# A change to a kernel

A Trainium2 kernel in raw Bass for eight cores. Each change is traced through the code before it is run; then its result is given, and at the end why.

## The inputs

From the reference program:

~~~python
D_MODEL = 1024
BATCH = 16
SEQ = 2048
DEPTH = 1
DEC_BATCH = 32
DEC_SEQ = 32
PAST_LEN = 2048
CHUNK = 64
D_LRU = D_MODEL
N_LRU_HEADS = 16
LRU_BLOCK = D_LRU // N_LRU_HEADS
LRU_C = 8.0
CONV_W = 4
POOL_WINDOWS = (2, 4, 8, 16)
N_POOL_GROUPS = len(POOL_WINDOWS)
D_POOL = D_MODEL // 2
POOL_GROUP = D_POOL // N_POOL_GROUPS
POOL_OUT_GROUP = D_MODEL // N_POOL_GROUPS
POOL_STATE = max(POOL_WINDOWS) - 1
D_PLE = 256
EPS = 1e-6
SPLITS = (D_LRU, 2 * D_LRU, 2 * D_LRU + D_POOL, 2 * D_LRU + D_POOL + D_MODEL,
          2 * D_LRU + D_POOL + 2 * D_MODEL)
IN_COLS = 2 * D_LRU + D_POOL + 3 * D_MODEL
kernel_name = "hybrid_rglru_pool_streaming_step"
def setup_inputs(seed: int = 0) -> dict:
    key = jax.random.key(seed)
    ks = jax.random.split(key, 32)
    f32 = jnp.float32
    nrm = lambda k, shape, s: jax.random.normal(k, shape, f32) * s
    a0 = jax.random.uniform(ks[13], (DEPTH, D_LRU), f32, 0.9, 0.999)
    s = a0 ** (1.0 / LRU_C)
    lru_lambda = jnp.log(s) - jnp.log1p(-s)
    return {
        "x_prompt": nrm(ks[0], (BATCH, SEQ, D_MODEL), 1.0),
        "x_sample": nrm(ks[1], (DEC_BATCH, DEC_SEQ, D_MODEL), 1.0),
        "p_prompt": nrm(ks[2], (DEPTH, BATCH, SEQ, D_PLE), 1.0),
        "p_sample": nrm(ks[3], (DEPTH, DEC_BATCH, DEC_SEQ, D_PLE), 1.0),
        "state_conv": nrm(ks[4], (DEPTH, DEC_BATCH, CONV_W - 1, D_LRU), 1.0),
        "state_lru": nrm(ks[5], (DEPTH, DEC_BATCH, D_LRU), 0.5),
        "state_pool": nrm(ks[6], (DEPTH, DEC_BATCH, POOL_STATE, D_POOL), 1.0),
        "norm_mix": 1.0 + nrm(ks[7], (DEPTH, D_MODEL), 0.05),
        "w_in": nrm(ks[8], (DEPTH, D_MODEL, IN_COLS), D_MODEL ** -0.5),
        "conv_w": nrm(ks[9], (DEPTH, CONV_W, D_LRU), CONV_W ** -0.5),
        "conv_b": nrm(ks[10], (DEPTH, D_LRU), 0.02),
        "w_rg_a": nrm(ks[11], (DEPTH, N_LRU_HEADS, LRU_BLOCK, LRU_BLOCK), LRU_BLOCK ** -0.5),
        "b_rg_a": nrm(ks[12], (DEPTH, D_LRU), 0.02),
        "w_rg_i": nrm(ks[14], (DEPTH, N_LRU_HEADS, LRU_BLOCK, LRU_BLOCK), LRU_BLOCK ** -0.5),
        "b_rg_i": nrm(ks[15], (DEPTH, D_LRU), 0.02),
        "lru_lambda": lru_lambda,
        "w_pool": nrm(ks[16], (DEPTH, N_POOL_GROUPS, POOL_GROUP, POOL_OUT_GROUP), POOL_GROUP ** -0.5),
        "b_pool": nrm(ks[17], (DEPTH, N_POOL_GROUPS, POOL_OUT_GROUP), 0.02),
        "pool_scale": 1.0 + nrm(ks[18], (DEPTH, D_MODEL), 0.1),
        "w_out": nrm(ks[19], (DEPTH, D_MODEL, D_MODEL), D_MODEL ** -0.5),
        "norm_ple": 1.0 + nrm(ks[20], (DEPTH, D_MODEL), 0.05),
        "w_ple_gate": nrm(ks[21], (DEPTH, D_MODEL, D_MODEL), D_MODEL ** -0.5),
        "w_ple": nrm(ks[22], (DEPTH, D_PLE, D_MODEL), D_PLE ** -0.5),
        "final_norm": 1.0 + nrm(ks[23], (D_MODEL,), 0.05),
    }
~~~

## The kernel

This version passes the check below. Parts that the changes do not touch are left out, as marked.

~~~python
import numpy as np
from contextlib import ExitStack
import concourse.bass as bass
import concourse.mybir as mybir
from concourse.bass_utils import run_bass_kernel_spmd
F32 = mybir.dt.float32
BF16 = mybir.dt.bfloat16
AF = mybir.ActivationFunctionType
ALU = mybir.AluOpType
NCORES = 8
EPS = 1e-6
D = 1024
IN_COLS = 5632
NM = IN_COLS // 128
RING_N = 10
NSTAGE = 6
LOOK = 7
SAMPLE = 8
G2, CW, CB, BA, BI, LAM, BP, PSC = 8, 16, 48, 56, 64, 72, 80, 88
HBA, HBI, CL, HCL, BPS = 0, 8, 16, 24, 32
EVEN = dict(halo=-0.5618, xl=0.0, copy=0.0597, save=0.5928, gl=0.1655, conv=0.1166, ml=0.2069, tgl=0.2685,
            tml=0.4572, sml=0.6266, gates=1.2168, tri=1.33, exp=2.321, ti=1.5711, min=2.3304, sqrt=2.5586,
# ... lines 23 to 25 left out
ODD = dict(halo=-0.2559, xl=0.0, copy=0.0412, save=1.1518, gl=0.0998, conv=0.2148, ml=0.2853, tgl=0.1658,
# ... lines 27 to 30 left out
OUT = dict(pb=0.68, o=0.5518, cadd=0.6414, cast=0.8392, csq=1.0673, crs=1.3206, t=1.273, pgm=2.29, th=2.4607,
           f=2.4914, gate=2.5127, res=2.52, ysq=3.0178, yrs=3.1065, fin=3.4123, store=3.7054)
L_STEPS = (("halo", "pool"), ("xl", "pe"), ("copy", "act"), ("save", "pool"), ("gl", "pe"), ("conv", "dve"),
           ("ml", "pe"), ("tgl", "act"), ("tml", "act"), ("sml", "dve"), ("xcb", "act"), ("gates", "pe"),
           ("tri", "act"), ("exp", "act"), ("ti", "dve"), ("min", "dve"), ("a2", "act"), ("sqrt", "act"),
           ("scan", "dve"), ("out", "pool"))
Q1_STEPS = (("xphalo", "pool"), ("xp", "pe"), ("xpcopy", "act"), ("win", "dve"), ("psave", "pool"), ("pl", "dve"))
Q2_STEPS = (("gp", "pe"), ("mp", "pe"), ("tgp", "act"), ("pg", "pe"), ("tmp", "act"), ("smp", "dve"),
            ("spg", "dve"), ("add", "pool"))
ENGINES = ("pe", "act", "dve", "pool", "sp")
TWO_BANKS = ("gates", "o", "pgm", "f", "wp", "sc")
EMPTIES = {("act", "copy"): ("xl",), ("act", "tgl"): ("gl",), ("act", "tml"): ("ml",), ("act", "tri"): ("gates",),
           ("act", "xpcopy"): ("xp",), ("act", "tgp"): ("gp",), ("act", "tmp"): ("mp",), ("dve", "spg"): ("pg",),
           ("dve", "cadd"): ("o",), ("act", "th"): ("pgm",), ("dve", "gate"): ("f",), ("act", "acp"): ("atr",),
           ("act", "stcp"): ("st",), ("dve", "cv"): ("cv",), ("dve", "wp"): ("wp",), ("dve", "sc"): ("sc",)}
W_COL = dict(xl=0, gl=8, ml=28, xp=16, gp=20, mp=36)
def ntiles(S):
    return 1 if S == SAMPLE else 4
A_TILES = [(S, j) for S in range(9) for j in range(ntiles(S))]
A_ORDER = list(range(16)) + [32] + list(range(16, 32))
NAT = len(A_TILES)
def base(S):
    return 20 + 8 * (S - 2)
def l_slot(S, c):
    if S == SAMPLE:
        return base(3 + c // 2) + c
    return 2 * c + S if S < 2 else base(S) + c
def q1_slot(S, g):
    if S == SAMPLE:
        return base(3 + g) + 2 * g + 1
    return 4 * g + S if S < 2 else base(S) + 2 * g + 1
def q2_slot(S, c):
    if S == SAMPLE:
        return base(3 + c // 2) + c + 2
    return 2 * c + 2 + S if S < 2 else base(S) + c + 2
def host(S, c, per=2):
    return 3 + c // per if S == SAMPLE else 0 if S < 2 else S
def plan():
    ev = []
    def at(tau, eng, step, it=0):
        ev.append((tau, len(ev), eng, step, it))
    for S in range(9):
        late = 0.003 if S == SAMPLE else 0.0
        for c in range(8):
            t = l_slot(S, c)
            F = ODD if t % 2 else EVEN
            for step, eng in L_STEPS:
                at(t + F[step] + late, eng, step, (S, c))
            t = q2_slot(S, c)
            F = ODD if t % 2 else EVEN
            for step, eng in Q2_STEPS:
                at(t + F[step] + late, eng, step, (S, c))
        for g in range(4):
            t = q1_slot(S, g)
            F = ODD if t % 2 else EVEN
            for step, eng in Q1_STEPS:
                at(t + F["win" if step == "psave" else step] + late, eng, step, (S, g))
    def a_tile(k, t2, sq, sc):
        i = A_ORDER.index(k)
        at(sq, "act", "asq", k)
# ... lines 91 to 109 left out
    for S in range(3, 8):
        for j, d in enumerate((-6, -4, -2, -1)):
            t2 = base(S) + d
            F = ODD if t2 % 2 else EVEN
# ... lines 114 to 125 left out
        for step, eng in (("pb", "pool"), ("o", "pe"), ("cadd", "dve"), ("cast", "dve"), ("csq", "act"), ("crs", "dve"),
                          ("t", "sp"), ("pgm", "pe"), ("th", "act"), ("f", "pe"), ("gate", "dve"),
                          ("res", "dve" if pi >= 29 else "pool"), ("ysq", "act"), ("yrs", "dve"), ("fin", "dve"),
                          ("store", "sp")):
# ... lines 130 to 134 left out
    for S, t in ((3, base(3) + 10.45), (7, base(7) + 12.0773), (SAMPLE, base(6) + 11.31)):
# ... lines 136 to 160 left out
    for tau, _, eng, step, it in ev:
        if step in W_COL:
# ... lines 163 to 171 left out
    def load(tau):
        nonlocal n_load, seq
        if n_load < NM and n_load < n + NSTAGE:
            at2.append((tau, 10 ** 6 + seq, "sp", "wload", n_load))
            n_load += 1
            seq += 1
# ... lines 178 to 206 left out
        _, _, eng, step, it = what
# ... lines 208 to 219 left out
    order = {e: [] for e in ENGINES}
# ... lines 221 to 226 left out
    for tau, _, eng, step, it in ev:
# ... lines 228 to 236 left out
    return order, fetch, index, last, [k for k, _ in c_order], banks
def c_buf(pi):
    return ("x", pi - 29) if 29 <= pi < 32 else ("r", pi % 3)
def build_program(stop=None):
    nc = bass.Bass("TRN2", target_bir_lowering=False)
    es = ExitStack()
    def din(name, shape, dt=F32):
        return nc.dram_tensor(name, shape, dt, kind="ExternalInput").ap()
    def dout(name, shape):
        return nc.dram_tensor(name, shape, F32, kind="ExternalOutput").ap()
# ... lines 247 to 278 left out
    d_wsc = nc.dram_tensor("win_bf16", [NM, 128, 1024], BF16, kind="Internal").ap()
    def sb(name, shape, dt=F32):
        return es.enter_context(nc.sbuf_tensor(name, shape, dt))[:]
    WOUT = sb("wout", [128, 8 * 1024], BF16)
    WPG = sb("wpg", [128, 8 * 1024], BF16)
    WPE = sb("wpe", [128, 2 * 1024], BF16)
    WA = sb("wa", [128, 8 * 128], BF16)
    WI = sb("wi", [128, 8 * 128], BF16)
    WPOOL = sb("wpool", [128, 4 * 256], BF16)
    G3 = sb("g3bc", [128, 1024])
    G1BC = sb("g1bc", [128, 1024])
    IDF = sb("identf", [128, 128])
    IDB = sb("identb", [128, 128], BF16)
    CV = sb("cvec", [128, 96])
    CV2 = sb("cvec2", [128, 40])
    INVC = sb("invc", [128, 4 * 16])
    NEGH = sb("negh", [128, 1])
    SC16 = sb("sc16", [128, 8 * 16])
    SP60 = sb("sp60", [128, 4 * 60])
    CONVH = [sb("convh%d" % c, [128, 3]) for c in range(8)]
    HST = [sb("hst%d" % c, [128, 1]) for c in range(8)]
    POOLH = [sb("poolh%d" % g, [128, 15]) for g in range(4)]
    STP = sb("stgp", [128, 92])
    STS = sb("stgs", [128, 4 * 92])
    XS = [sb("xs%d" % i, [128, 1024]) for i in range(3)]
    XRT = sb("xrt", [128, 4 * 1024])
    XR = [XRT[:, i * 1024:(i + 1) * 1024] for i in range(3)]
    TGC = XRT[:, 3072:4096]
    UB = [sb("ub%d" % i, [128, 1024], BF16) for i in range(2)]
    U2 = [sb("u2_%d" % i, [128, 1024], BF16) for i in range(2)]
    JUNK = sb("junk", [128, 1024], BF16)
    UT = [sb("ut%d" % i, [128, 8 * 512], BF16) for i in range(2)]
    MG = [sb("mg%d" % i, [128, 8 * 512], BF16) for i in range(2)]
    UTS = sb("uts", [128, 8 * 128], BF16)
    MGS = sb("mgs", [128, 8 * 128], BF16)
    RING = [sb("wr%d" % i, [128, 1024], BF16) for i in range(RING_N)]
    WKT = sb("wk", [128, 14 * 512])
    WKTS = sb("wks", [128, 12 * 128])
    XLW = [sb("xlw%d" % i, [128, 515]) for i in range(2)]
    XPW = sb("xpw", [128, 16 + 527])
    XLWS = sb("xlws", [128, 4 * 35])
    XPWS = sb("xpws", [128, 4 * 63])
    SA = sb("sa", [128, 543])
    SAS = sb("sas", [128, 4 * 63])
    XCB = [sb("xcb%d" % i, [128, 512], BF16) for i in range(2)]
    XCBS = [sb("xcbs%d" % i, [128, 128], BF16) for i in range(2)]
    PL = [sb("pl%d" % i, [128, 512], BF16) for i in range(2)]
    PLS = sb("pls", [128, 128], BF16)
    T16 = sb("t16", [128, 16])
    STA = [sb("sta%d" % i, [128, 4]) for i in range(5)]
    STC = [sb("stc%d" % i, [128, 4]) for i in range(5)]
    U2T = [sb("u2t%d" % i, [128, 8 * 128], BF16) for i in range(2)]
    P32 = [sb("p32_%d" % i, [128, 256]) for i in range(2)]
    PB = [sb("pb%d" % i, [128, 256], BF16) for i in range(2)]
    PT = [sb("pt%d" % i, [128, 256], BF16) for i in range(2)]
    ps_t = es.enter_context(nc.psum_tensor("psum", [128, 8 * 512], F32))
    PS = [ps_t[:, i * 512:(i + 1) * 512] for i in range(8)]
# ... lines 336 to 342 left out
    sc16_v = SC16.rearrange("p (c n) -> p c n", c=8)
    sp60_v = SP60.rearrange("p (g n) -> p g n", g=4)
    wpgf = WPG.bitcast(F32)
    WPGST = [wpgf[:, h * 1024:(h + 1) * 1024] for h in range(4)]
    WST = [WPGST[0], WPGST[1], XR[0], WPGST[2], WPGST[3], XR[1]]
    UST = [XR[2], TGC]
    mg0f = MG[0].bitcast(F32)
    MG0ST = [mg0f[:, h * 1024:(h + 1) * 1024] for h in range(2)]
    def ring(t, width, first, n):
        return [t[:, (first + i) * width:(first + i + 1) * width] for i in range(n)]
    ACC, TR, TI, AA, TM, TG = (ring(WKT, 512, f, n) for f, n in ((0, 2), (2, 2), (4, 2), (6, 2), (10, 3), (13, 1)))
    TG2, TM2 = (ring(WKT, 512, f, 1) for f in (8, 9))
    ACCS, TRS, TIS, AAS, TMS, TGS = (ring(WKTS, 128, f, n)
# ... lines 356 to 359 left out
    VS = TM[1]
    S1 = WKTS[:, 0:1024]
    S2 = UTS.bitcast(F32)
    order, fetch, index, last_use, c_tiles, banks = plan()
    rank = {}
    for eng in ENGINES:
        n = {}
        for step, it in order[eng]:
            n[step] = n.get(step, 0) + 1
            rank[step, it] = n[step]
    def R(step, *it):
        return rank[step, it if len(it) > 1 else it[0]]
    l_list = sorted(((S, c) for S in range(8) for c in range(8)), key=lambda v: l_slot(*v))
    q1_list = sorted(((S, g) for S in range(8) for g in range(4)), key=lambda v: q1_slot(*v))
    q2_list = sorted(((S, c) for S in range(8) for c in range(8)), key=lambda v: q2_slot(*v))
    def back(items, it, n):
        items = [(SAMPLE, i) for i in range(8)] if it[0] == SAMPLE else items
        i = items.index(it) - n
        return items[i] if i >= 0 else None
    def turn(items, it, n):
        return (it[1] if it[0] == SAMPLE else items.index(it)) % n
    names = ("warm g1row ones idf idb spread g1bc vs0 wgz negh xpz "
             "asq ars apow asc atr acp "
             "halo xl copy acc0 save gl conv ml tgl tml sml xcb gates tri exp ti min a2 sqrt mul scan hst out "
             "xphalo xp xpcopy win psave pl gp mp tgp pg tmp smp spg add "
             "pb o cadd cast csq crs cpow pgm th f gate resp resd ysq yrs ypow fin "
             "st stcp stst cv cvd cve cvf iota cvg inv wg wpmm wp scmm sc "
             "vecs wgld wpld scld g3 woutld wpeld wpg wcast_act wcast_dve").split()
    s = {n: es.enter_context(nc.semaphore(n)) for n in names}
    def slots(name, n):
        return [es.enter_context(nc.semaphore("%s%d" % (name, i))) for i in range(n)]
# ... lines 391 to 401 left out
    def xbuf(i):
        return XS[i] if i < 3 else MG0ST[i - 3] if i < 5 else (XR[2], TGC, X7)[i - 5] if i < 8 else XS[(i - 8) % 3]
    def xin(i):
        return (s_x[i], 16) if i < 8 else (s_x[(i - 8) % 3], 16 * (2 + (i - 8) // 3))
    def cbuf(pi):
        kind, b = c_buf(pi)
        return (XR if kind == "r" else XS)[b], (b if kind == "r" else 3 + b)
    c_load, y_store, n_cl = {}, {}, {}
    for step, it in order["sp"]:
        if step == "cload":
            b = cbuf(it)[1]
            n_cl[b] = n_cl.get(b, 0) + 1
            c_load[it] = y_store[it] = 16 * n_cl[b]
    def emptied(step, it, hf):
        if step == "xl":
            return s["acc0"], rank["copy", it]
        if step in ("gates", "o", "pgm", "f"):
            reader = dict(gates="tri", o="cadd", pgm="th", f="gate")[step]
            return s[reader], 2 * rank[reader, it] - 1 + hf
        if step in ("spread", "wp", "sc"):
            return s["g1bc" if step == "spread" else step], hf + 1
        reader = dict(atr="acp", gl="tgl", ml="tml", xp="xpcopy", gp="tgp", mp="tmp", pg="spg", st="stcp", cv="cv")[step]
        return s[reader], rank[reader, it]
    def bank(step, it, hf=0):
        return PS[banks[step, it, hf][0]]
    saved_at = {}
    n_save = [0] * RING_N
    for step, it in order["sp"]:
# ... lines 430 to 432 left out
    def chunk(step, it):
        n = index[host(it[0], it[1], 1 if step == "xp" else 2), W_COL[step] + it[1]]
        if n < NM:
            return n, s["wcast_act" if n % 2 else "wcast_dve"], n // 2 + 1
        r = n % RING_N
        return n, s_ring[r], 16 * ((n - r) // RING_N + 1 - (NM - 1 - r) // RING_N - 1)
    first_user = {}
    for step, it in order["pe"]:
        if step in W_COL:
            first_user.setdefault(chunk(step, it)[0], (step, it))
    def shape(S):
        return (4, 32, 128) if S == SAMPLE else (1, 512, 512)
    def seg(ap, S):
        return ap.rearrange("p (s l) -> p s l", s=shape(S)[0])
    def ut_of(S):
        return (UTS if S == SAMPLE else UT[S % 2]).rearrange("p (k n) -> p k n", k=8)
    def mg_of(S):
        return (MGS if S == SAMPLE else MG[S % 2]).rearrange("p (k n) -> p k n", k=8)
    def xlw_of(it):
        t = XLWS if it[0] == SAMPLE else XLW[l_slot(*it) % 2]
        return t.rearrange("p (s w) -> p s w", s=shape(it[0])[0])
    def xpw_of(S):
        t = XPWS if S == SAMPLE else XPW
        return t, t.rearrange("p (s w) -> p s w", s=shape(S)[0])[:, :, 16:]
    def sa_of(S):
        t = SAS if S == SAMPLE else SA
        return t, t.rearrange("p (s w) -> p s w", s=shape(S)[0])[:, :, 16:]
    def pl_of(it):
        return PLS if it[0] == SAMPLE else PL[turn(q1_list, it, 2)]
    def work(prompt, sample, items, it):
        t = sample if it[0] == SAMPLE else prompt
        return t[turn(items, it, len(t))][:, 0:shape(it[0])[2]]
    def acc_of(it):
        return work(ACC, ACCS, l_list, it)
    def tr_of(it):
        return work(TR, TRS, l_list, it)
    def ti_of(it):
        return work(TI, TIS, l_list, it)
    def aa_of(it):
        return work(AA, AAS, l_list, it)
    def tm_of(it):
        return work(TM, TMS, l_list, it)
    def tg_of(it):
        return work(TG, TGS, l_list, it)
    def xcb_of(it):
        return work(XCB, XCBS, l_list, it)
    def x_src(k):
        S, j = A_TILES[k]
        r = S * 512 + j * 128
        return d_xs[:, :] if S == SAMPLE else d_xp[r:r + 128, :]
    def p_src(k):
        S, j = A_TILES[k]
        r = S * 512 + j * 128
        return d_ps[:, :] if S == SAMPLE else d_pp[r:r + 128, :]
    def y_dst(k):
        S, j = A_TILES[k]
        r = S * 512 + j * 128
        return o_ys[:, :] if S == SAMPLE else o_yp[r:r + 128, :]
    def tg_tail(pi):
        return pi >= 29 and pi % 2 == 1
    def tgc_of(pi):
        return MG0ST[0] if tg_tail(pi) else TGC
    def res_done(pi):
        return (s["resd"], R("res", pi) - R("res", 29) + 1) if pi >= 29 else (s["resp"], R("res", pi))
    def firsts(S):
        return S in (0, 4)
    def lasts(S):
        return S in (3, 7, SAMPLE)
    def pe_program(pe):
        def take(step, it, hf=0):
            b, before = banks[step, it, hf]
            if before:
                pe.wait_ge(*emptied(*before))
            return PS[b]
        def project(step, it):
            S, c = it
            N = shape(S)[2]
            n, sem, val = chunk(step, it)
            b = take(step, it)
            ut_v = ut_of(S)
            wv = RING[n % RING_N].rearrange("p (k n) -> p k n", k=8)
            if first_user[n] == (step, it):
                pe.wait_ge(sem, val)
            for kc in range(8):
                mm = pe.matmul(b[:, 0:N], lhsT=wv[:, kc, :], rhs=ut_v[:, kc, :], start=(kc == 0), stop=(kc == 7))
            mm.then_inc(s[step], 1)
# ... lines 519 to 523 left out
        for step, it in order["pe"]:
# ... lines 525 to 544 left out
            elif step == "gates":
                S, c = it
                N = shape(S)[2]
# ... lines 548 to 553 left out
            elif step == "pg":
                S, c = it
                N = shape(S)[2]
# ... lines 557 to 589 left out
                    mm.then_inc(s["f"], 1)
            elif step == "st":
                S = it
                nseg = shape(S)[0]
                ST = STS if S == SAMPLE else STP
                pe.wait_ge(s["hst"], R("out", S, 7))
                pe.wait_ge(s["save"], R("save", S, 7))
                pe.wait_ge(s["psave"], R("psave", S, 3))
                b = take(step, it)
                for g in range(nseg):
                    mm = pe.transpose(out=b[0:92, g * 128:(g + 1) * 128], in_=ST[:, g * 92:(g + 1) * 92], identity=IDF)
                mm.then_inc(s["st"], 1)
            elif step == "cv":
                pe.wait_ge(s["idf"], 2)
# ... lines 604 to 623 left out
    def act_program(act):
        act.wait_ge(s["negh"], 1)
        act.activation(out=JUNK[:, 0:1], in_=NEGH, func=AF.Square).then_inc(s["warm"], 1)
        junk = s["warm"], 1
        for step, it in order["act"]:
# ... lines 629 to 637 left out
            elif step == "acp":
                S, j = A_TILES[it]
                act.wait_ge(s["atr"], R("atr", it))
                act.activation(out=ut_of(S)[:, :, j * 128:(j + 1) * 128],
                               in_=bank("atr", it).bitcast(BF16).rearrange("p (k n) -> p k n", k=8),
                               func=AF.Copy).then_inc(s["acp"], 1)
            elif step == "wcast":
                n = it
                act.wait_ge(s_wst[n % NSTAGE], 16 * (n // NSTAGE + 1))
                if n >= RING_N:
                    st, who = last_use[fetch[n - RING_N]]
                    act.wait_ge(s[st], rank[st, who])
                    act.wait_ge(s_save[n % RING_N], saved_at[n - RING_N])
                act.activation(out=RING[n % RING_N], in_=WST[n % NSTAGE], func=AF.Copy).then_inc(s["wcast_act"], 1)
            elif step == "copy":
                S, c = it
                nseg, L, N = shape(S)
                b = bank("xl", it)
                act.wait_ge(s["xl"], R("xl", S, c))
                if back(l_list, it, 2 if S != SAMPLE else 1):
                    was = back(l_list, it, 2 if S != SAMPLE else 1)
                    act.wait_ge(s["conv"], 3 * R("conv", *was))
                    act.wait_ge(s["save"], R("save", *was))
                act.activation(out=xlw_of(it)[:, :, 3:3 + L], in_=seg(b[:, 0:N], S), func=AF.Copy).then_inc(s["copy"], 1)
                if back(l_list, it, 2):
                    act.wait_ge(s["ti"], R("ti", *back(l_list, it, 2)))
                elif S == SAMPLE:
                    act.wait_ge(s["sc"], 2)
                else:
                    act.wait_ge(s["wg"], 2)
                act.wait_ge(s["cv"], 1)
                act.activation(out=acc_of(it), in_=b[:, 0:N], func=AF.Identity,
                               scale=CV[:, CW + 24 + c:CW + 25 + c],
                               bias=CV[:, CB + c:CB + c + 1]).then_inc(s["acc0"], 1)
            elif step == "xcb":
                act.wait_ge(s["conv"], 3 * R("conv", *it))
                if back(l_list, it, 2):
                    act.wait_ge(s["gates"], 2 * R("gates", *back(l_list, it, 2)))
                act.activation(out=xcb_of(it), in_=acc_of(it), func=AF.Copy).then_inc(s["xcb"], 1)
            elif step == "tgl":
                S, c = it
                act.wait_ge(s["gl"], R("gl", S, c))
                if back(l_list, it, 1):
                    act.wait_ge(s["sml"], R("sml", *back(l_list, it, 1)))
                if S == SAMPLE and c >= 3:
                    act.wait_ge(s["add"], R("add", S, c - 3))
                act.activation(out=tg_of(it), in_=bank("gl", it)[:, 0:shape(S)[2]], func=AF.Silu).then_inc(s["tgl"], 1)
            elif step == "tml":
                S, c = it
                act.wait_ge(s["ml"], R("ml", S, c))
                if back(l_list, it, 2 if S == SAMPLE else 3):
                    act.wait_ge(s["out"], R("out", *back(l_list, it, 2 if S == SAMPLE else 3)))
                elif S != SAMPLE:
                    act.wait_ge(s["cv"], 1)
                act.activation(out=tm_of(it), in_=bank("ml", it)[:, 0:shape(S)[2]], func=AF.Tanh,
                               scale=0.5).then_inc(s["tml"], 1)
            elif step == "tri":
                S, c = it
                N = shape(S)[2]
                act.wait_ge(s["gates"], 2 * R("gates", S, c) - 1)
                if back(l_list, it, 2):
                    act.wait_ge(s["mul"], R("scan", *back(l_list, it, 2)))
                    act.wait_ge(s["out"], R("out", *back(l_list, it, 2)))
                act.activation(out=tr_of(it), in_=bank("gates", it, 0)[:, 0:N], func=AF.Tanh, scale=0.5,
                               bias=CV2[:, HBA + c:HBA + c + 1]).then_inc(s["tri"], 1)
                act.wait_ge(s["gates"], 2 * R("gates", S, c))
                act.activation(out=ti_of(it), in_=bank("gates", it, 1)[:, 0:N], func=AF.Tanh, scale=0.5,
                               bias=CV2[:, HBI + c:HBI + c + 1]).then_inc(s["tri"], 1)
# ... lines 706 to 784 left out
            elif step == "stcp":
                S = it
                act.wait_ge(s["st"], R("st", S))
                act.wait_ge(s["pl"], R("pl", *{3: (4, 0), 7: (7, 3), SAMPLE: (7, 0)}[S]))
                if R("stcp", S) > 1:
                    act.wait_ge(s["stst"], 16 * states[S])
                n = shape(S)[0] * 128
                act.activation(out=SA[0:92, 0:n], in_=bank("st", S)[0:92, 0:n], func=AF.Copy).then_inc(s["stcp"], 1)
    n_scan = {}
    for step, it in order["dve"]:
        if step == "scan":
            n_scan[it] = (n_scan[last_scan] if n_scan else 0) + shape(it[0])[0]
            last_scan = it
    def scans(S, c):
        return n_scan[S, c]
    states, n = {}, 0
    for step, it in order["sp"]:
        if step == "stst":
            states[it] = n
            n += 3 * shape(it)[0]
    n_states = n
    def dve_program(dve):
        def rstd(st, eps):
            return dve.tensor_scalar(out=st[:, 2:3], in0=st[:, 0:1], scalar1=1.0 / D, scalar2=eps, op0=ALU.mult,
                                     op1=ALU.add)
        dve.wait_ge(s["idf"], 2)
        dve.tensor_copy(out=IDB, in_=IDF).then_inc(s["idb"], 1)
        for hf in range(2):
            dve.wait_ge(s["spread"], hf + 1)
            dve.tensor_copy(out=G1BC[:, hf * 512:(hf + 1) * 512], in_=bank("spread", 0, hf)).then_inc(s["g1bc"], 1)
        for step, it in order["dve"]:
            if step == "ars":
# ... lines 817 to 819 left out
            elif step == "asc":
# ... lines 821 to 827 left out
                dve.scalar_tensor_tensor(out=UB[i % 2], in0=xbuf(i), scalar=STA[i % 5][:, 1:2], in1=G1BC,
                                         op0=ALU.mult, op1=ALU.mult).then_inc(s["asc"], 1)
            elif step == "wcast":
                n = it
                dve.wait_ge(s_wst[n % NSTAGE], 16 * (n // NSTAGE + 1))
                if n >= RING_N:
                    st, who = last_use[fetch[n - RING_N]]
                    dve.wait_ge(s[st], rank[st, who])
                    dve.wait_ge(s_save[n % RING_N], saved_at[n - RING_N])
                dve.tensor_copy(out=RING[n % RING_N], in_=WST[n % NSTAGE]).then_inc(s["wcast_dve"], 1)
            elif step == "conv":
                S, c = it
                nseg, L, N = shape(S)
                xlw_v = xlw_of(it)
                acc_v = seg(acc_of(it), S)
                dve.wait_ge(s["halo"], R("halo", S, c))
                dve.wait_ge(s["acc0"], R("copy", S, c))
                for j in (1, 2, 3):
                    k = 3 - j
                    if j > 1:
                        dve.wait_ge(s["conv"], 3 * R("conv", S, c) - 4 + j)
                    dve.scalar_tensor_tensor(out=acc_v, in0=xlw_v[:, :, 3 - j:3 - j + L],
                                             scalar=CV[:, CW + k * 8 + c:CW + k * 8 + c + 1], in1=acc_v,
                                             op0=ALU.mult, op1=ALU.add).then_inc(s["conv"], 1)
            elif step == "sml":
                dve.wait_ge(s["tgl"], R("tgl", *it))
                dve.wait_ge(s["tml"], R("tml", *it))
                dve.scalar_tensor_tensor(out=tm_of(it), in0=tm_of(it), scalar=1.0, in1=tg_of(it), op0=ALU.add,
                                         op1=ALU.mult).then_inc(s["sml"], 1)
            elif step == "ti":
                dve.wait_ge(s["tri"], 2 * R("tri", *it))
                dve.wait_ge(s["xcb"], R("xcb", *it))
                dve.scalar_tensor_tensor(out=ti_of(it), in0=ti_of(it), scalar=1.0, in1=acc_of(it), op0=ALU.add,
                                         op1=ALU.mult).then_inc(s["ti"], 1)
            elif step == "min":
                dve.wait_ge(s["exp"], R("exp", *it))
                dve.tensor_scalar(out=aa_of(it), in0=aa_of(it), scalar1=1.0 - 2.0 ** -24, scalar2=None,
                                  op0=ALU.min).then_inc(s["min"], 1)
            elif step == "scan":
                S, c = it
                nseg, L, N = shape(S)
                ti, a2, aa = ti_of(it), tr_of(it), aa_of(it)
                dve.wait_ge(s["sqrt"], R("sqrt", S, c))
                dve.wait_ge(s["ti"], R("ti", S, c))
                if firsts(S):
                    dve.memset(a2[:, 0:1], 0.5).then_inc(s["inv"], 1)
                    dve.wait_ge(s["inv"], 6 + len([v for v in order["dve"][:order["dve"].index((step, it)) + 1]
                                                   if v[0] == "scan" and firsts(v[1][0])]))
                dve.tensor_tensor(out=ti, in0=ti, in1=a2, op=ALU.mult).then_inc(s["mul"], 1)
                dve.wait_ge(s["mul"], R("scan", S, c))
                if S != SAMPLE and not firsts(S):
                    dve.wait_ge(s["hst"], R("out", S - 1, c))
                for g in range(nseg):
                    init = 0.0 if firsts(S) else sc16_v[:, c, 12 + g:13 + g] if S == SAMPLE else HST[c]
# ... lines 882 to 884 left out
            elif step == "win":
                S, g = it
                nseg, L, N = shape(S)
                W = 15 + L
# ... lines 889 to 904 left out
            elif step == "pl":
                S, g = it
                nseg, L, N = shape(S)
                W = 15 + L
# ... lines 909 to 988 left out
            elif step == "cv2":
# ... lines 990 to 996 left out
                for g in range(4):
                    dve.tensor_scalar(out=invc_v[:, g, :], in0=invc_v[:, g, :], scalar1=float(2 ** (g + 1)),
                                      scalar2=None, op0=ALU.min).then_inc(s["inv"], 1)
                dve.wait_ge(s["inv"], 5)
                dve.reciprocal(out=INVC, in_=INVC).then_inc(s["inv"], 1)
# ... lines 1002 to 1005 left out
            elif step == "wp":
                for hf in range(2):
                    h = slice(hf * 512, (hf + 1) * 512)
                    dve.wait_ge(s["wpmm"], hf + 1)
                    dve.tensor_tensor(out=WPOOL[:, h], in0=WPA[:, h], in1=bank("wp", 0, hf),
                                      op=ALU.mult).then_inc(s["wp"], 1)
            elif step == "sc":
                dve.wait_ge(s["scmm"], 1)
                dve.tensor_copy(out=SC16, in_=bank("sc", 0, 0)[:, 0:128]).then_inc(s["sc"], 1)
                dve.wait_ge(s["scmm"], 2)
                dve.tensor_copy(out=SP60, in_=bank("sc", 0, 1)[:, 0:240]).then_inc(s["sc"], 1)
            elif step == "wpg":
                u = it
# ... lines 1019 to 1022 left out
                dve.tensor_scalar(out=wpg_v[:, u, :], in0=UST[u % 2], scalar1=CV[:, G2 + u:G2 + u + 1], scalar2=0.5,
                                  op0=ALU.mult, op1=ALU.mult).then_inc(s["wpg"], 1)
    def pool_program(pool):
        def rsqrt(st):
            return pool.tensor_tensor(out=st[:, 1:2], in0=st[:, 2:3], in1=NEGH, op=ALU.pow)
        pool.memset(P32[0][0:1, 0:128], 1.0).then_inc(s["ones"], 1)
        pool.memset(NEGH, -0.5).then_inc(s["negh"], 1)
        pool.memset(XPW[:, 0:16], 0.0).then_inc(s["xpz"], 1)
        pool.memset(XPWS.rearrange("p (s w) -> p s w", s=4)[:, :, 0:16], 0.0).then_inc(s["xpz"], 1)
        pool.memset(IDF, 1.0).then_inc(s["idf"], 1)
        pool.wait_ge(s["idf"], 1)
        pool.affine_select(out=IDF, in_=IDF, pattern=[[-1, 128]], compare_op=ALU.is_equal, fill=0.0, base=0,
                           channel_multiplier=1).then_inc(s["idf"], 1)
# ... lines 1036 to 1039 left out
        for step, it in order["pool"]:
            if step == "apow":
                i = A_ORDER.index(it)
                pool.wait_ge(s["ars"], R("ars", it))
                rsqrt(STA[i % 5]).then_inc(s["apow"], 1)
            elif step == "halo":
                S, c = it
                v = xlw_of(it)
                was = back(l_list, it, 1 if S == SAMPLE else 2)
                if was:
                    pool.wait_ge(s["conv"], 3 * R("conv", *was))
                if firsts(S):
                    pool.memset(v[:, :, 0:3], 0.0).then_inc(s["halo"], 1)
                elif S == SAMPLE:
                    pool.wait_ge(s["sc"], 1)
                    pool.tensor_copy(out=v[:, :, 0:3],
                                     in_=sc16_v[:, c, 0:12].rearrange("p (s r) -> p s r", r=3)).then_inc(s["halo"], 1)
                else:
                    pool.wait_ge(s["save"], R("save", S - 1, c))
                    pool.tensor_copy(out=v[:, :, 0:3], in_=CONVH[c].unsqueeze(1)).then_inc(s["halo"], 1)
            elif step == "save":
                S, c = it
                nseg, L, N = shape(S)
                v = xlw_of(it)
                pool.wait_ge(s["copy"], R("copy", S, c))
                if lasts(S):
                    if S == 7:
                        pool.wait_ge(s["st"], R("st", 3))
                    stv = (STS if S == SAMPLE else STP).rearrange("p (s n) -> p s n", s=nseg)
                    pool.tensor_copy(out=stv[:, :, 0:24].rearrange("p s (r c) -> p s r c", c=8)[:, :, :, c],
                                     in_=v[:, :, L:L + 3]).then_inc(s["save"], 1)
                else:
                    pool.wait_ge(s["halo"], R("halo", S, c))
                    pool.tensor_copy(out=CONVH[c].unsqueeze(1), in_=v[:, :, L:L + 3]).then_inc(s["save"], 1)
            elif step == "out":
                S, c = it
                nseg, L, N = shape(S)
                ti = ti_of(it)
                pool.wait_ge(s["scan"], scans(S, c))
                if lasts(S):
                    if S == 7:
                        pool.wait_ge(s["st"], R("st", 3))
                    stv = (STS if S == SAMPLE else STP).rearrange("p (s n) -> p s n", s=nseg)
                    pool.tensor_copy(out=stv[:, :, 84 + c:85 + c], in_=seg(ti, S)[:, :, L - 1:L]).then_inc(s["hst"], 1)
                else:
                    pool.tensor_copy(out=HST[c], in_=ti[:, N - 1:N]).then_inc(s["hst"], 1)
                pool.wait_ge(s["sml"], R("sml", S, c))
                if S == 0:
                    pool.wait_ge(s["asc"], R("asc", A_ORDER[3 + c // 4]))
                elif 2 <= S < SAMPLE and c == 0:
                    pool.wait_ge(s["o"], 2 * R("o", c_tiles.index(4 * (S - 2) + 3)))
                pool.tensor_tensor(out=mg_of(S)[:, c, :], in0=ti, in1=tm_of(it), op=ALU.mult).then_inc(s["out"], 1)
            elif step == "xphalo":
                S, g = it
                v = xpw_of(S)[1]
                was = back(q1_list, it, 1)
                if was:
                    pool.wait_ge(s["pl"], R("pl", *was))
                if firsts(S):
                    pool.memset(v[:, :, 0:15], 0.0).then_inc(s["xphalo"], 1)
                elif S == SAMPLE:
                    pool.wait_ge(s["sc"], 2)
                    pool.tensor_copy(out=v[:, :, 0:15],
                                     in_=sp60_v[:, g, :].rearrange("p (s r) -> p s r", r=15)).then_inc(s["xphalo"], 1)
# ... lines 1104 to 1150 left out
    def sp_program(sp):
# ... lines 1152 to 1154 left out
        for step, it in order["sp"]:
# ... lines 1156 to 1226 left out
            elif step == "stst":
                S = it
# ... lines 1229 to 1277 left out
    def _(e):
        sp_program(e)
    @block.tensor
    def _(e):
        pe_program(e)
    @block.scalar
    def _(e):
        act_program(e)
    @block.vector
    def _(e):
        dve_program(e)
    @block.gpsimd
    def _(e):
        pool_program(e)
    es.close()
    return nc
_CACHE = {}
def _get_program():
    if "nc" not in _CACHE:
        _CACHE["nc"] = build_program()
    return _CACHE["nc"]
def kernel(x_prompt, x_sample, p_prompt, p_sample, state_conv, state_lru, state_pool,
# ... lines 1300 to 1324 left out
    R = res.results
# ... lines 1326 to 1333 left out
    return tuple(np.ascontiguousarray(a.astype(np.float32)) for a in (y_prompt, y_sample, ncp, nlp, npp, ncs, nls, nps))
~~~

## The check

Each version is built for the chip and then run in the instruction-level simulator with its race detector on. The run must end, and the outputs must be finite and agree with the reference within bounds. A version can fail by a data race, a semaphore race, a deadlock, NaN or inf, wrong values, a read of memory that it has not written, or a refusal by the build. The simulator fills memory that was never written with NaN and refuses most reads of bytes that still belong to an earlier tile.

## Change 1, to the kernel above

~~~diff
--- before.py
+++ after.py
@@ -39,7 +39,7 @@
             ("spg", "dve"), ("add", "pool"))
 ENGINES = ("pe", "act", "dve", "pool", "sp")
 TWO_BANKS = ("gates", "o", "pgm", "f", "wp", "sc")
-EMPTIES = {("act", "copy"): ("xl",), ("act", "tgl"): ("gl",), ("act", "tml"): ("ml",), ("act", "tri"): ("gates",),
+EMPTIES = {("dve", "conv"): ("xl",), ("act", "tgl"): ("gl",), ("act", "tml"): ("ml",), ("act", "tri"): ("gates",),
            ("act", "xpcopy"): ("xp",), ("act", "tgp"): ("gp",), ("act", "tmp"): ("mp",), ("dve", "spg"): ("pg",),
            ("dve", "cadd"): ("o",), ("act", "th"): ("pgm",), ("dve", "gate"): ("f",), ("act", "acp"): ("atr",),
            ("act", "stcp"): ("st",), ("dve", "cv"): ("cv",), ("dve", "wp"): ("wp",), ("dve", "sc"): ("sc",)}
@@ -63,6 +63,10 @@
     if S == SAMPLE:
         return base(3 + c // 2) + c + 2
     return 2 * c + 2 + S if S < 2 else base(S) + c + 2
+def firsts(S):
+    return S in (0, 4)
+def lasts(S):
+    return S in (3, 7, SAMPLE)
 def host(S, c, per=2):
     return 3 + c // per if S == SAMPLE else 0 if S < 2 else S
 def plan():
@@ -75,7 +79,8 @@
             t = l_slot(S, c)
             F = ODD if t % 2 else EVEN
             for step, eng in L_STEPS:
-                at(t + F[step] + late, eng, step, (S, c))
+                if S == SAMPLE or step != "halo" and (step != "save" or not lasts(S)):
+                    at(t + F[step] + late, eng, step, (S, c))
             t = q2_slot(S, c)
             F = ODD if t % 2 else EVEN
             for step, eng in Q2_STEPS:
@@ -314,7 +319,8 @@
     RING = [sb("wr%d" % i, [128, 1024], BF16) for i in range(RING_N)]
     WKT = sb("wk", [128, 14 * 512])
     WKTS = sb("wks", [128, 12 * 128])
-    XLW = [sb("xlw%d" % i, [128, 515]) for i in range(2)]
+    HW = sb("hw", [128, 9])
+    HC = [sb("hc%d" % c, [128, 3]) for c in range(8)]
     XPW = sb("xpw", [128, 16 + 527])
     XLWS = sb("xlws", [128, 4 * 35])
     XPWS = sb("xpws", [128, 4 * 63])
@@ -380,7 +386,7 @@
         return (it[1] if it[0] == SAMPLE else items.index(it)) % n
     names = ("warm g1row ones idf idb spread g1bc vs0 wgz negh xpz "
              "asq ars apow asc atr acp "
-             "halo xl copy acc0 save gl conv ml tgl tml sml xcb gates tri exp ti min a2 sqrt mul scan hst out "
+             "hwz halo xl copy acc0 tail hc save gl conv ml tgl tml sml xcb gates tri exp ti min a2 sqrt mul scan hst out "
              "xphalo xp xpcopy win psave pl gp mp tgp pg tmp smp spg add "
              "pb o cadd cast csq crs cpow pgm th f gate resp resd ysq yrs ypow fin "
              "st stcp stst cv cvd cve cvf iota cvg inv wg wpmm wp scmm sc "
@@ -414,7 +420,7 @@
             c_load[it] = y_store[it] = 16 * n_cl[b]
     def emptied(step, it, hf):
         if step == "xl":
-            return s["acc0"], rank["copy", it]
+            return s["conv"], convs(*it)
         if step in ("gates", "o", "pgm", "f"):
             reader = dict(gates="tri", o="cadd", pgm="th", f="gate")[step]
             return s[reader], 2 * rank[reader, it] - 1 + hf
@@ -440,6 +446,9 @@
     for step, it in order["pe"]:
         if step in W_COL:
             first_user.setdefault(chunk(step, it)[0], (step, it))
+    tails = {it: i + 1 for i, it in enumerate(it for st, it in order["act"] if st == "copy" and it[0] != SAMPLE)}
+    hcs = {it: i for i, it in enumerate(it for st, it in order["pool"] if st == "save" and it[0] != SAMPLE)}
+    n_prompt_copy = {c: rank["copy", (SAMPLE, c)] - c - 1 for c in range(8)}
     def shape(S):
         return (4, 32, 128) if S == SAMPLE else (1, 512, 512)
     def seg(ap, S):
@@ -448,9 +457,7 @@
         return (UTS if S == SAMPLE else UT[S % 2]).rearrange("p (k n) -> p k n", k=8)
     def mg_of(S):
         return (MGS if S == SAMPLE else MG[S % 2]).rearrange("p (k n) -> p k n", k=8)
-    def xlw_of(it):
-        t = XLWS if it[0] == SAMPLE else XLW[l_slot(*it) % 2]
-        return t.rearrange("p (s w) -> p s w", s=shape(it[0])[0])
+    xlws_v = XLWS.rearrange("p (s w) -> p s w", s=4)
     def xpw_of(S):
         t = XPWS if S == SAMPLE else XPW
         return t, t.rearrange("p (s w) -> p s w", s=shape(S)[0])[:, :, 16:]
@@ -494,10 +501,6 @@
         return MG0ST[0] if tg_tail(pi) else TGC
     def res_done(pi):
         return (s["resd"], R("res", pi) - R("res", 29) + 1) if pi >= 29 else (s["resp"], R("res", pi))
-    def firsts(S):
-        return S in (0, 4)
-    def lasts(S):
-        return S in (3, 7, SAMPLE)
     def pe_program(pe):
         def take(step, it, hf=0):
             b, before = banks[step, it, hf]
@@ -593,7 +596,10 @@
                 nseg = shape(S)[0]
                 ST = STS if S == SAMPLE else STP
                 pe.wait_ge(s["hst"], R("out", S, 7))
-                pe.wait_ge(s["save"], R("save", S, 7))
+                if S == SAMPLE:
+                    pe.wait_ge(s["save"], R("save", S, 7))
+                else:
+                    pe.wait_ge(s["tail"], tails[S, 7])
                 pe.wait_ge(s["psave"], R("psave", S, 3))
                 b = take(step, it)
                 for g in range(nseg):
@@ -654,11 +660,11 @@
                 nseg, L, N = shape(S)
                 b = bank("xl", it)
                 act.wait_ge(s["xl"], R("xl", S, c))
-                if back(l_list, it, 2 if S != SAMPLE else 1):
-                    was = back(l_list, it, 2 if S != SAMPLE else 1)
-                    act.wait_ge(s["conv"], 3 * R("conv", *was))
-                    act.wait_ge(s["save"], R("save", *was))
-                act.activation(out=xlw_of(it)[:, :, 3:3 + L], in_=seg(b[:, 0:N], S), func=AF.Copy).then_inc(s["copy"], 1)
+                if S == SAMPLE:
+                    if c:
+                        act.wait_ge(s["conv"], convs(S, c - 1))
+                        act.wait_ge(s["save"], R("save", S, c - 1))
+                    act.activation(out=xlws_v[:, :, 3:3 + L], in_=seg(b[:, 0:N], S), func=AF.Copy).then_inc(s["copy"], 1)
                 if back(l_list, it, 2):
                     act.wait_ge(s["ti"], R("ti", *back(l_list, it, 2)))
                 elif S == SAMPLE:
@@ -669,8 +675,17 @@
                 act.activation(out=acc_of(it), in_=b[:, 0:N], func=AF.Identity,
                                scale=CV[:, CW + 24 + c:CW + 25 + c],
                                bias=CV[:, CB + c:CB + c + 1]).then_inc(s["acc0"], 1)
+                if S != SAMPLE and not lasts(S):
+                    if not firsts(S):
+                        act.wait_ge(s["save"], R("save", S - 1, c))
+                    act.activation(out=CONVH[c], in_=b[:, N - 3:N], func=AF.Copy).then_inc(s["tail"], 1)
+                elif S != SAMPLE:
+                    if S == 7:
+                        act.wait_ge(s["st"], R("st", 3))
+                    act.activation(out=STP[:, 0:24].rearrange("p (r c) -> p r c", c=8)[:, :, c], in_=b[:, N - 3:N],
+                                   func=AF.Copy).then_inc(s["tail"], 1)
             elif step == "xcb":
-                act.wait_ge(s["conv"], 3 * R("conv", *it))
+                act.wait_ge(s["conv"], convs(*it))
                 if back(l_list, it, 2):
                     act.wait_ge(s["gates"], 2 * R("gates", *back(l_list, it, 2)))
                 act.activation(out=xcb_of(it), in_=acc_of(it), func=AF.Copy).then_inc(s["xcb"], 1)
@@ -797,6 +812,13 @@
             last_scan = it
     def scans(S, c):
         return n_scan[S, c]
+    n_conv, n = {}, 0
+    for step, it in order["dve"]:
+        if step == "conv":
+            n += 3 if it[0] == SAMPLE or firsts(it[0]) else 4
+            n_conv[it] = n
+    def convs(S, c):
+        return n_conv[S, c]
     states, n = {}, 0
     for step, it in order["sp"]:
         if step == "stst":
@@ -838,17 +860,29 @@
             elif step == "conv":
                 S, c = it
                 nseg, L, N = shape(S)
-                xlw_v = xlw_of(it)
-                acc_v = seg(acc_of(it), S)
-                dve.wait_ge(s["halo"], R("halo", S, c))
-                dve.wait_ge(s["acc0"], R("copy", S, c))
+                acc = acc_of(it)
+                n = convs(S, c) - (3 if S == SAMPLE or firsts(S) else 4)
+                if S == SAMPLE:
+                    dve.wait_ge(s["acc0"], R("copy", S, c))
+                else:
+                    dve.wait_ge(s["tail"], tails[S, c])
+                if S == SAMPLE:
+                    dve.wait_ge(s["halo"], R("halo", S, c))
+                elif not firsts(S):
+                    dve.wait_ge(s["save"], R("save", S - 1, c))
+                    dve.tensor_tensor(out=acc[:, 0:3], in0=acc[:, 0:3], in1=HC[c], op=ALU.add).then_inc(s["conv"], 1)
+                    n += 1
                 for j in (1, 2, 3):
-                    k = 3 - j
-                    if j > 1:
-                        dve.wait_ge(s["conv"], 3 * R("conv", S, c) - 4 + j)
-                    dve.scalar_tensor_tensor(out=acc_v, in0=xlw_v[:, :, 3 - j:3 - j + L],
-                                             scalar=CV[:, CW + k * 8 + c:CW + k * 8 + c + 1], in1=acc_v,
-                                             op0=ALU.mult, op1=ALU.add).then_inc(s["conv"], 1)
+                    w = CV[:, CW + (3 - j) * 8 + c:CW + (3 - j) * 8 + c + 1]
+                    if j > 1 or S != SAMPLE and not firsts(S):
+                        dve.wait_ge(s["conv"], n)
+                    if S == SAMPLE:
+                        dve.scalar_tensor_tensor(out=seg(acc, S), in0=xlws_v[:, :, 3 - j:3 - j + L], scalar=w,
+                                                 in1=seg(acc, S), op0=ALU.mult, op1=ALU.add).then_inc(s["conv"], 1)
+                    else:
+                        dve.scalar_tensor_tensor(out=acc[:, j:N], in0=bank("xl", it)[:, 0:N - j], scalar=w,
+                                                 in1=acc[:, j:N], op0=ALU.mult, op1=ALU.add).then_inc(s["conv"], 1)
+                    n += 1
             elif step == "sml":
                 dve.wait_ge(s["tgl"], R("tgl", *it))
                 dve.wait_ge(s["tml"], R("tml", *it))
@@ -1026,6 +1060,7 @@
         def rsqrt(st):
             return pool.tensor_tensor(out=st[:, 1:2], in0=st[:, 2:3], in1=NEGH, op=ALU.pow)
         pool.memset(P32[0][0:1, 0:128], 1.0).then_inc(s["ones"], 1)
+        pool.memset(HW, 0.0).then_inc(s["hwz"], 1)
         pool.memset(NEGH, -0.5).then_inc(s["negh"], 1)
         pool.memset(XPW[:, 0:16], 0.0).then_inc(s["xpz"], 1)
         pool.memset(XPWS.rearrange("p (s w) -> p s w", s=4)[:, :, 0:16], 0.0).then_inc(s["xpz"], 1)
@@ -1044,33 +1079,36 @@
                 rsqrt(STA[i % 5]).then_inc(s["apow"], 1)
             elif step == "halo":
                 S, c = it
-                v = xlw_of(it)
-                was = back(l_list, it, 1 if S == SAMPLE else 2)
-                if was:
-                    pool.wait_ge(s["conv"], 3 * R("conv", *was))
-                if firsts(S):
-                    pool.memset(v[:, :, 0:3], 0.0).then_inc(s["halo"], 1)
-                elif S == SAMPLE:
-                    pool.wait_ge(s["sc"], 1)
-                    pool.tensor_copy(out=v[:, :, 0:3],
-                                     in_=sc16_v[:, c, 0:12].rearrange("p (s r) -> p s r", r=3)).then_inc(s["halo"], 1)
+                if c:
+                    pool.wait_ge(s["conv"], convs(S, c - 1))
+                pool.wait_ge(s["sc"], 1)
+                pool.tensor_copy(out=xlws_v[:, :, 0:3],
+                                 in_=sc16_v[:, c, 0:12].rearrange("p (s r) -> p s r", r=3)).then_inc(s["halo"], 1)
+            elif step == "save" and it[0] == SAMPLE:
+                S, c = it
+                pool.wait_ge(s["copy"], R("copy", S, c) - n_prompt_copy[c])
+                stv = STS.rearrange("p (s n) -> p s n", s=4)
+                pool.tensor_copy(out=stv[:, :, 0:24].rearrange("p s (r c) -> p s r c", c=8)[:, :, :, c],
+                                 in_=xlws_v[:, :, 32:35]).then_inc(s["save"], 1)
+            elif step == "save":
+                S, c = it
+                h, hc = CONVH[c], HC[c]
+                pool.wait_ge(s["tail"], tails[S, c])
+                pool.wait_ge(s["conv"], convs(S, c))
+                if hcs[S, c]:
+                    pool.wait_ge(s["save"], R("save", S, c) - 1)
                 else:
-                    pool.wait_ge(s["save"], R("save", S - 1, c))
-                    pool.tensor_copy(out=v[:, :, 0:3], in_=CONVH[c].unsqueeze(1)).then_inc(s["halo"], 1)
-            elif step == "save":
-                S, c = it
-                nseg, L, N = shape(S)
-                v = xlw_of(it)
-                pool.wait_ge(s["copy"], R("copy", S, c))
-                if lasts(S):
-                    if S == 7:
-                        pool.wait_ge(s["st"], R("st", 3))
-                    stv = (STS if S == SAMPLE else STP).rearrange("p (s n) -> p s n", s=nseg)
-                    pool.tensor_copy(out=stv[:, :, 0:24].rearrange("p s (r c) -> p s r c", c=8)[:, :, :, c],
-                                     in_=v[:, :, L:L + 3]).then_inc(s["save"], 1)
-                else:
-                    pool.wait_ge(s["halo"], R("halo", S, c))
-                    pool.tensor_copy(out=CONVH[c].unsqueeze(1), in_=v[:, :, L:L + 3]).then_inc(s["save"], 1)
+                    pool.wait_ge(s["hwz"], 1)
+                w = CV[:, CW:CW + 24].rearrange("p (k c) -> p k c", c=8)[:, :, c]
+                pool.tensor_tensor(out=HW[:, 0:3], in0=h, in1=w[:, 0:1].broadcast_to([128, 3]),
+                                   op=ALU.mult).then_inc(s["hc"], 1)
+                pool.tensor_tensor(out=HW[:, 3:5], in0=h[:, 1:3], in1=w[:, 1:2].broadcast_to([128, 2]),
+                                   op=ALU.mult).then_inc(s["hc"], 1)
+                pool.tensor_tensor(out=HW[:, 6:7], in0=h[:, 2:3], in1=w[:, 2:3], op=ALU.mult).then_inc(s["hc"], 1)
+                pool.wait_ge(s["hc"], 4 * hcs[S, c] + 3)
+                pool.tensor_tensor(out=hc, in0=HW[:, 0:3], in1=HW[:, 3:6], op=ALU.add).then_inc(s["hc"], 1)
+                pool.wait_ge(s["hc"], 4 * hcs[S, c] + 4)
+                pool.tensor_tensor(out=hc, in0=hc, in1=HW[:, 6:9], op=ALU.add).then_inc(s["save"], 1)
             elif step == "out":
                 S, c = it
                 nseg, L, N = shape(S)
~~~

### Trace

1. The hunks, in order.
 - `EMPTIES`: the `xl` bank is released by DVE `conv` instead of ACT `copy`.
 - `firsts`/`lasts` become module functions. `plan` drops every prompt `halo`, and `save` for S=3 and S=7.
 - Buffers: `XLW` (2×515 fp32) goes; `HW` [128,9] and `HC[8]` [128,3] come. Semaphores `hwz`, `tail`, `hc` are added.
 - `emptied("xl")` returns `conv` at `convs(*it)`. `tails`, `hcs`, `n_prompt_copy`, `n_conv` are new tables.
 - PE `st` waits on `tail` for prompts.
 - ACT `copy`: only the sample writes `XLWS`; prompts write `CONVH[c]` or `STP` from PSUM after `acc0`.
 - DVE `conv`: prompts read the PSUM bank at shifted columns and add `HC[c]` when not first.
 - Pool: `HW` memset; `halo` is sample only; prompt `save` builds `HC[c]`.

2. Build questions. `firsts` is called inside `plan` and now sits above it. `convs` is defined after `emptied`, but is called only while the engine programs are emitted, so the closure is filled. SBUF shrinks by 4120 bytes and grows by 36+96. The printed `names` list now has 99 entries plus slot semaphores, against the 256 on the core, of which some are reserved. `conv` totals 16·3+48·4+24=264 increments; the Trainium skill states no cap on a value, and DMA counters here use multiples of 16 over long streams.

3. Operands. `dve.scalar_tensor_tensor(out=acc[:, j:N], in0=bank("xl", it)[:, 0:N - j], ...)` has one PSUM tensor, one SBUF tensor and an SBUF pointer scalar, all from partition 0. The Trainium skill's PSUM page allows VectorE at most one tensor input from PSUM, so this fits. Output and `in1` are the same access pattern. Pool touches only `HW`, `HC`, `CONVH`, `CV`, all SBUF. `w[:, 0:1].broadcast_to([128, 3])` is a stride-0 read of one column.

4. Arithmetic. With h=[x₋₃,x₋₂,x₋₁], column 0 needs w0·h0+w1·h1+w2·h2, column 1 w0·h1+w1·h2, column 2 w0·h2. `HW[:,0:3]`=w0·h, `HW[:,3:5]`=w1·[h1,h2], `HW[:,6:7]`=w2·h2; columns 5, 7 and 8 stay 0 from the memset. The two adds give exactly those three numbers. Taps j=1,2,3 use weight index 2,1,0 on x[l−j]; columns below j are untouched. Agreement is exact up to rounding order.

5. Is the `conv` count right? First trip (0,c): three increments, n starts at `convs-3`; j=1 has no wait, j=2 waits one more, j=3 two more. Middle (1,c): four; n starts at `convs-4`, `tensor_tensor` raises it, and j=1 waits `convs-3`, closing the overlap on `acc[:,1:3]`. Sample: three. `xcb` and `emptied` wait for `convs`, the last increment.

6. Does DVE see the bank and `acc`? `dve.wait_ge(s["tail"], tails[S, c])` is behind `acc0` on ACT, which is strict FIFO by the Trainium skill's TensorE page. FIFO queueing alone does not establish completion for every consumer, but the sample branch has the mirror case: it waits `acc0`, issued after the `XLWS` write, the same form the old conv used in the checked program. The tail reads the same bank as `acc0` and increments later on that engine. ACT and DVE therefore do not meet in this bank, and PE reuses it only after `convs`.

7. `CONVH[c]` rewrite. For S=1,2,5,6 ACT waits `save(S-1,c)`, all of which exist, since S=3 and S=7 are never S−1 there. For S=4 there is no such wait; can Pool still be reading the S=2 value? copy(4,0) waits `ti` of back 2, (3,6), at slot 34; DVE passed conv(3,0), which waits `save(2,0)`, at slot 28. copy(4,1) waits ti(3,7), and later c wait ti(4,·), behind every conv(3,·) on DVE. Each such conv waited on `save(2,c)`, so the read is over.

8. `HC[c]`: save(S,c) waits `convs(S,c)`, the only reader of the old value. The next reader, conv(S+1,c), waits `save(S,c)`. At S=4 it is not read; save(4,c) follows conv(3,c) through the same counter. `HW`: the first save waits `hwz`; later ones wait `save` ≥ R−1, so every earlier save has finished. The adds wait 4·hcs+3 and 4·hcs+4: first trip 3 and 4, second 7 and 8, last (hcs=47) 191 and 192. The Pool rule that consecutive instructions are no barrier is met by these waits. The three products write disjoint columns.

9. `CV` on Pool: the `tail` wait follows ACT's `act.wait_ge(s["cv"], 1)`, so the weights are there.

10. `STP`: S=3 is the first write of columns 0:24; S=7 waits `st` for S=3. PE `st` waits `tails[S, 7]`, behind all eight columns. Columns 24:84 and 84:92 keep their own semaphores. No column is left unwritten.

11. Sample. `copy` is now incremented only by the sample; `R("copy",S,c) - n_prompt_copy[c]` equals c+1: 1 first, 8 last. `halo` ranks count sample halos only. Columns 0:3 are rewritten after conv(8,c−1); columns 3:35 after both conv and save of c−1. `save` of columns 32:35 does not overlap `halo`.

12. Removed waits. Prompt `copy` lost `conv` and `save` of back 2, which guarded `XLW`, now gone; `ti` of back 2 still guards `acc`. Pool's old halo guards protected the same buffer. No printed user of `XLW` or of 3·R("conv") remains.

13. Deadlock? Tightest pair: save(0,c) at 2c+0.5928, needing conv(0,c) at 2c+0.1166; copy(1,c) needs that save at 2c+1.0412, conv(1,c) at 2c+1.2148. For odd slots save is at +1.1518, with the next chunk several slots on: save(1,7) at 16.15, copy(2,7) at 27. st(3) is at 38.45, copy(7,0) at 60. All new waits point back in plan time. Whether the longer bank hold suits the allocator sits in left-out lines of `plan`.

14. Weighing: no fault followed to a failure. The riskiest access is the DVE read of the `xl` bank beyond ACT's use, closed by the `tail` wait and by `return s["conv"], convs(*it)` before PE's reuse. Residual risk lies in bank pressure in the unseen allocator. The forecast is a pass.

Verdict before the run: it passes the check (chance of passing: 83 in 100).

### Result

The version passed the check. It also gave the right result on a Trainium2 chip.

## Why change 1 passed

A near version failed with a data race:

~~~text
PsumBankConflict: PSUM bank conflict (core 0): DVE READ(psum) and the earlier Activation READ(psum) both use PSUM bank 1, partitions 0-31, and nothing orders them: the earlier instruction is Activation instruction #19 and engine DVE is only synchronized with Activation instructions through #18.
Prior Instruction I-7773 : ACT Activation out=[dt.float32@convh0_set:[[3, 128], [1, 3]]] in=[dt.float32@psum_set+1021:[[4096, 128], [1, 3]], 0, 1, 0] func=ActivationFunctionType.Copy  update:S[tail]++1
[cut]
~~~

From that version to this one:

~~~diff
--- before.py
+++ after.py
@@ -863,5 +863,8 @@
                 acc = acc_of(it)
                 n = convs(S, c) - (3 if S == SAMPLE or firsts(S) else 4)
-                dve.wait_ge(s["acc0"], R("copy", S, c))
+                if S == SAMPLE:
+                    dve.wait_ge(s["acc0"], R("copy", S, c))
+                else:
+                    dve.wait_ge(s["tail"], tails[S, c])
                 if S == SAMPLE:
                     dve.wait_ge(s["halo"], R("halo", S, c))
~~~

It could most easily break in bank `xl`. A prompt chunk's PSUM bank now has three readers: ACT's `acc0`, ACT's three-column tail copy, and DVE's shifted taps. The PSUM page of the Trainium skill says that any two engines on one bank × quadrant at once collide, reads against reads included, and the checker's message reports such a pair, two reads here, when nothing orders them.

`dve.wait_ge(s["tail"], tails[S, c])` keeps DVE out until the last ACT read has completed. `return s["conv"], convs(*it)` keeps PE out until the last tap.

The near version waited for `acc0` only. Its message names ACT instruction #19, a Copy into `convh0_set` from `psum_set+1021`, which is 512 + 509: columns 509 to 511 of bank 1, the tail copy of a c = 0 chunk. DVE was "only synchronized with Activation instructions through #18", which fits `acc0` issued just before. The DVE read is likely the j = 1 tap of `conv`; the printed message does not name it. The single differing wait closes exactly that gap. The near version on a chip is not run; by the skill's rule that overlap could collide there.

In the original kernel the DVE conv read `XLW` or `XLWS` in SBUF, so it never met ACT's reads of an `xl` result in PSUM.

The trace in hindsight. Step 6 decided it: it names the `tail` wait that the near version lacked.

Step 2 is false in "`firsts` is called inside `plan`": the changed line of `plan` calls `lasts`, which moved above it as well, so the conclusion stands.

Step 3 is false in "Pool touches only `HW`, `HC`, `CONVH`, `CV`": the changed Pool code also touches `XLWS`, `SC16` and `STS`, all SBUF. Step 12 is false in "Pool's old halo guards protected the same buffer": the old wait on `save` of S−1 ordered the read of `CONVH[c]`.

Step 10's columns 24:84 rest on `psave`, step 2's semaphore total on the slot lists, and step 13's bank pressure on the rest of `plan`, all in lines left out. The build and the pass settle those doubts for this version.

To carry over. When a change makes a second engine read a PSUM bank directly, check that its wait covers the other engine's last access to that bank, reads included, and not just the access that produced its other operand.
